# A change to a kernel

A Trainium2 kernel in raw Bass. Each change is traced through the code before it is run; then its result is given, and at the end why.

## The inputs

From the reference program:

~~~python
D_MODEL = 1024
BATCH = 1
SEQ = 256
DEPTH = 1
POOL_WIDTH = D_MODEL // 2
POOL_WINDOWS = (2, 4, 8, 16)
N_POOL_GROUPS = 4
POOL_GROUP = POOL_WIDTH // N_POOL_GROUPS
HEAD_DIM = 64
N_Q_HEADS = (D_MODEL // 2) // HEAD_DIM
N_KV_HEADS = N_Q_HEADS // 4
Q_PER_KV = N_Q_HEADS // N_KV_HEADS
ATTN_WIDTH = N_Q_HEADS * HEAD_DIM
KV_WIDTH = N_KV_HEADS * HEAD_DIM
WINDOW = 128
BLOCK = 128
N_BUCKETS = 32
MAX_DISTANCE = 128
N_EXPERTS = 32
TOP_K = 4
D_FF = D_MODEL
SWIGLU_LIMIT = 7.0
SWIGLU_ALPHA = 1.702
RMS_EPS = 1e-5
IN_WIDTH = POOL_WIDTH + ATTN_WIDTH + 2 * KV_WIDTH + 2 * D_MODEL
SPLITS = (POOL_WIDTH,
          POOL_WIDTH + ATTN_WIDTH,
          POOL_WIDTH + ATTN_WIDTH + KV_WIDTH,
          POOL_WIDTH + ATTN_WIDTH + 2 * KV_WIDTH,
          POOL_WIDTH + ATTN_WIDTH + 2 * KV_WIDTH + D_MODEL)
kernel_name = "hybrid_pool_swa_sink_moe"
_drawn_inputs = setup_inputs
def setup_inputs(seed: int = 0) -> dict:
    key = jax.random.key(seed)
    ks = jax.random.split(key, 20)
    f32 = jnp.float32
    n = lambda k, shape, s: jax.random.normal(k, shape, f32) * s
    return {
        "x": n(ks[0], (BATCH, SEQ, D_MODEL), 1.0),
        "norm1_g": 1.0 + n(ks[1], (DEPTH, D_MODEL), 0.02),
        "w_in": n(ks[2], (DEPTH, D_MODEL, IN_WIDTH), D_MODEL ** -0.5),
        "pool_w": n(ks[3], (DEPTH, N_POOL_GROUPS, POOL_GROUP, POOL_GROUP), POOL_GROUP ** -0.5),
        "pool_scale": 1.0 + n(ks[4], (DEPTH, POOL_WIDTH), 0.02),
        "w_pool_proj": n(ks[5], (DEPTH, POOL_WIDTH, D_MODEL), POOL_WIDTH ** -0.5),
        "sinks": n(ks[6], (DEPTH, N_Q_HEADS), 1.0),
        "w_attn_proj": n(ks[7], (DEPTH, ATTN_WIDTH, D_MODEL), ATTN_WIDTH ** -0.5),
        "w_out": n(ks[8], (DEPTH, D_MODEL, D_MODEL), D_MODEL ** -0.5),
        "norm2_g": 1.0 + n(ks[9], (DEPTH, D_MODEL), 0.02),
        "w_router": n(ks[10], (DEPTH, D_MODEL, N_EXPERTS), D_MODEL ** -0.5),
        "b_router": n(ks[11], (DEPTH, N_EXPERTS), 0.01),
        "w_up": n(ks[12], (DEPTH, N_EXPERTS, D_MODEL, 2 * D_FF), D_MODEL ** -0.5),
        "b_up": n(ks[13], (DEPTH, N_EXPERTS, 2 * D_FF), 0.01),
        "w_down": n(ks[14], (DEPTH, N_EXPERTS, D_FF, D_MODEL), D_FF ** -0.5),
        "b_down": n(ks[15], (DEPTH, N_EXPERTS, D_MODEL), 0.01),
        "rel_bias": n(ks[16], (N_BUCKETS, N_Q_HEADS), 0.5),
        "final_g": 1.0 + n(ks[17], (D_MODEL,), 0.02),
    }
def setup_inputs(seed=0):
    import zlib
    import numpy as np
    out = dict(_drawn_inputs(seed))
    spreads = {}
    factors = {'sinks': 2.829, 'b_up': 8.0, 'b_down': 8.0, 'final_g': 2.871}
    for name, (base, spread) in spreads.items():
        noise = np.random.default_rng([zlib.crc32(name.encode()), seed]).standard_normal(out[name].shape)
        drawn = base * np.exp(spread * noise) if base else spread * noise
        out[name] = __import__('jax').numpy.asarray(drawn.astype(out[name].dtype))
    for name, factor in factors.items():
        out[name] = (out[name] * factor).astype(out[name].dtype)
    return out
~~~

## The kernel

This version passes the check below. Parts that the changes do not touch are left out, as marked.

~~~python
import math
from contextlib import ExitStack
import numpy as np
import concourse.bass as bass
from concourse import mybir
F32 = mybir.dt.float32
I32 = mybir.dt.int32
ALU = mybir.AluOpType
ACT = mybir.ActivationFunctionType
AX = mybir.AxisListType
P = 128
D = 1024
SEQ = 256
TT = SEQ // P
KD = D // P
POOL_WIDTH = 512
POOL_WINDOWS = (2, 4, 8, 16)
NG = len(POOL_WINDOWS)
PAD = max(POOL_WINDOWS)
HEADS, KV_HEADS, HD = 8, 2, 64
ATTN_WIDTH = HEADS * HD
KW = ATTN_WIDTH // P
WINDOW = 128
N_BUCKETS, MAX_DISTANCE = 32, 128
MASKED = -1e30
E, TOP_K = 32, 4
LIMIT, ALPHA, EPS = 7.0, 1.702, 1e-5
SLOTS = P // 2
PASSES = E // 2
ROUNDS = SEQ // SLOTS - 1
LISTED = 16
NJ, CH = 4, 512
CF = CH // 2
UNRANKED = 1024.0
NEVER = -3.0e38
R = 10
SLOT = KD * CH
LANDED = 16
BIAS_PASS = 2
C_U, C_KV, C_Q, C_GP, W_POOL, C_GPA, W_ATTN, C_GA, C_GA2, W_OUT0, W_OUT1 = range(11)
# ... lines 41 to 44 left out
KK, MH = 4, 2
UP_LOADS = 2 * KK
LOADS = UP_LOADS + 2 * MH
EXPERTS_AT = MIXER_LOADS
ALL_LOADS = EXPERTS_AT + PASSES * LOADS - 1
FIRST, LAST = 0, PASSES - 1
# ... lines 51 to 71 left out
def count_landed():
    loads = [len(range(slot, MIXER_LOADS, R)) for slot in range(R)]
    at = {}
    for g, i in ORDER:
        slot = (EXPERTS_AT + position(g, i)) % R
# ... lines 77 to 80 left out
        else:
            loads[slot] += 1
            at[g, i] = slot, loads[slot]
    return at, loads
# ... lines 85 to 91 stand in the diff
         + [("pool0", "act"), ("pool1", "act")]
         + [(f"scores1_{i}", "dve") for i in range(4)] + [(f"scores0_{i}", "dve") for i in range(2)]
         + [(f"gate{j}{half}", "dve") for j in range(LAST_POOL) for half in "ab"]
         + [(f"probsT{i}", "act" if i % 2 else "dve") for i in range(6)]
         + [(f"gate{LAST_POOL}{half}", "dve") for half in "ab"] + [("attn0", "dve"), ("attn1", "dve")]
         + [(f"gate{j}{half}", "dve") for j in range(LAST_POOL + 1, PAIRS) for half in "ab"]
# ... lines 98 to 100 left out
UNIT = {name: n for n, (name, _) in enumerate(UNITS)}
# ... lines 102 to 108 left out
def bucket_map():
    dist = 2 * WINDOW - 1 - np.arange(3 * WINDOW)
    inside = (dist >= 0) & (dist < WINDOW)
    rows = np.zeros((N_BUCKETS + 1, 3 * WINDOW), np.float32)
    rows[t5_bucket(np.clip(dist, 0, None))[inside], np.flatnonzero(inside)] = 1.0
    rows[N_BUCKETS, ~inside] = MASKED
    return rows
def hybrid_block_kernel(nc, x, norm1_g, w_in, pool_w, pool_scale, w_pool_proj, sinks, w_attn_proj,
# ... lines 117 to 122 left out
    with ExitStack() as ctx:
        def sb(name, shape, dt=F32):
            return ctx.enter_context(nc.sbuf_tensor(name, shape, dt))
        def sem(name):
            return ctx.enter_context(nc.semaphore(name))
        ring = sb("ring", [P, R, SLOT])
# ... lines 129 to 131 left out
        hT = h_buf[:, :].rearrange("p (k t) -> p k t", k=KD)
# ... lines 133 to 139 left out
        mixedT = m_buf[:, :].rearrange("p (k t) -> p k t", k=KD)
# ... lines 141 to 143 left out
        pooledT = u_buf[:, 0:NG * SEQ].rearrange("p (g t) -> p g t", g=NG)
# ... lines 145 to 150 left out
        z_buf = sb("z_buf", [P, D])
        zT = z_buf[:, :].rearrange("p (g t) -> p g t", g=NG)
        attnT = z_buf[:, :].rearrange("p (k t) -> p k t", k=KW)
# ... lines 154 to 169 left out
        ones, before = row_buf[:, 0:P], row_buf[:, P:2 * P]
        rows = row_buf[:, 0:P].rearrange("p (e s) -> p e s", e=2)
# ... lines 172 to 190 left out
        gate = sb("gate", [P, TT, E])
# ... lines 192 to 201 left out
        parts = y[:, 0:SEQ]
        g1_rows = y[0:KD, CH:CH + P]
        scores1 = ring[:, 7, 0:2048].rearrange("p (h k) -> p h k", h=HEADS)
        scores0 = ring[:, 7, 2048:3072].rearrange("p (h k) -> p h k", h=HEADS)
        band = ring[:, 8, 0:2048].rearrange("p (h k) -> p h k", h=HEADS)
        xT = ring[:, 8, 2048:4096].rearrange("p (k t) -> p k t", k=KD)
        qT = ring[:, 7, 3072:4096].rearrange("p (k t) -> p k t", k=KW)
        kT = ring[:, 9, 3072:3584].rearrange("p (k t) -> p k t", k=KV_HEADS)
        vv = ring[:, 9, 3584:3840].rearrange("p (t d) -> p t d", t=TT)
        probsT1 = ring[:, 9, 0:2048].rearrange("p (h k q) -> p h k q", h=HEADS, k=2)
        probsT0 = ring[:, 9, 2048:3072].rearrange("p (h q) -> p h q", h=HEADS)
# ... lines 213 to 218 stand in the diff
        fin_g = ring[:, fin_slot, 0:D]
        full = [sem(f"slot{i}_full") for i in range(R)]
        x_loaded = [sem("x0_loaded"), sem("x1_loaded")]
        g2_loaded, g1_turned, g1_ready, w_u_begun = sem("g2_loaded"), sem("g1_turned"), sem("g1_ready"), sem("w_u_begun")
# ... lines 223 to 235 left out
        unit_done = sem("unit_done")
        emptied = {"dve": sem("emptied_by_dve"), "act": sem("emptied_by_act")}
# ... lines 238 to 243 left out
        xT_moved, w_out0_done, first_done = sem("xT_moved"), sem("w_out0_done"), sem("first_done")
        w_rt_ready, deal_ready = sem("w_rt_ready"), sem("deal_ready")
        x1T_ready, x1sq_ready, x1sq_added = sem("x1T_ready"), sem("x1sq_ready"), sem("x1sq_added")
        summed = sem("summed")
# ... lines 248 to 253 stand in the diff
        chosen_ready, gates_ready = sem("chosen_ready"), sem("gates_ready")
        extra_ready = sem("extra_ready")
        up_done, cols_done = sem("up_done"), sem("cols_done")
        glu_ready, lin_ready = sem("glu_ready"), sem("lin_ready")
# ... lines 258 to 278 left out
        def emptied_at(name):
            if name == "rstd_rows":
                return hT_ready, KD
            if name.startswith("outT"):
                return x1T_ready, int(name[4:]) + 5
            if name == "squares":
                return std_ready, 2 * TT
            n = UNIT[name]
            by = UNITS[n][1]
            return emptied[by], sum(b == by for _, b in UNITS[:n + 1])
        def load_at(n):
            return full[n % R], LANDED * (n // R + 1)
# ... lines 291 to 296 left out
        def gate_weights(j):
            at = (GATE_POOL_AT if j <= LAST_POOL else GATE_ATTN_AT) + 2 * (j % (LAST_POOL + 1)) * P
            n = W_IN_LOAD[at // CH]
            wide = CH if n != C_GA2 else CH // 2
# ... lines 301 to 306 stand in the diff
        block = ctx.enter_context(nc.Block())
        @block.sync
        def _(sp):
            def load_w_in(n, c):
                wide = min(CH, w_in_d.shape[1] - c * CH)
                sp.dma_start(ring[:, n % R, 0:KD * wide].rearrange("p (k n) -> p k n", k=KD),
                             w_in_d[:, c * CH:c * CH + wide].rearrange("(k p) n -> p k n", p=P)).then_inc(full[n % R], LANDED)
            def load_rows(n, src):
                sp.dma_start(ring[:, n % R, :].rearrange("p (k n) -> p k n", n=D),
                             src.rearrange("(k p) n -> p k n", p=P)).then_inc(full[n % R], LANDED)
            def load_expert(slot, load, pair):
                dst = ring[:, slot, :]
                if load < UP_LOADS:
                    kk, e = load // 2, load % 2
                    src = w_up_d[bass.ds(pair * 2 + e, 1)].rearrange("e (p k) n -> p (e k n)", p=P)
                    sp.dma_start(dst, src[:, kk * SLOT:(kk + 1) * SLOT]).then_inc(full[slot], LANDED)
                else:
                    m, e = (load - UP_LOADS) // 2, load % 2
                    src = w_down_d[bass.ds(pair * 2 + e, 1), m * CH:(m + 1) * CH, :].rearrange("e (p k) n -> p (e k n)", p=P)
                    sp.dma_start(dst, src).then_inc(full[slot], LANDED)
            def load_two(g, i):
# ... lines 328 to 333 left out
                sp.dma_start(ring[:, slot:slot + 2, :].rearrange("p s n -> p (s n)"), src).then_inc(full[slot], LANDED)
            def load_half(slot, g, load, h, landed):
                part = slice(h * SLOT // 2, (h + 1) * SLOT // 2)
# ... lines 337 to 343 left out
                sp.dma_start(ring[:, slot, part], src[:, part]).then_inc(landed, 16)
            def load_tail():
                src = w_down_d[2 * LAST:2 * LAST + 2, CH:2 * CH, :].rearrange("e (p k) n -> p e k n", p=P)
                pieces = [(slice(0, 2), slice(0, D)), (slice(2, 3), slice(0, D)), (slice(3, 4), slice(0, CH)), (slice(3, 4), slice(CH, D))]
                for (ks, cols), landed in zip(pieces, tail_landed):
                    for e in range(2):
                        dst = ring[:, slot_of(LAST, LOADS - 2 + e), :].rearrange("p (k n) -> p k n", n=D)
                        sp.dma_start(dst[:, ks, cols], src[:, e, ks, cols]).then_inc(landed, 16)
# ... lines 352 to 354 left out
            for h, landed in enumerate((w_u_begun, full[C_U])):
                sp.dma_start(ring[:, C_U, h * SLOT // 2:(h + 1) * SLOT // 2].rearrange("p (k n) -> p k n", n=CH), w_u[h]).then_inc(landed, 16)
# ... lines 357 to 361 left out
            sp.wait_ge(unit_done, UNIT["pool1"] + 1)
            for j in range(NJ):
                sp.dma_start(bup[j * E:(j + 1) * E, :], b_up[0][:, j * CH:(j + 1) * CH]).then_inc(bup_loaded, 16)
# ... lines 365 to 371 left out
            sp.wait_ge(unit_done, UNIT["attn1"] + 1)
# ... lines 373 to 387 left out
            for load in (2, 3, 0, 4, 6, 5, 1, 8, 9, 10):
                slot = slot_of(FIRST, load)
                sp.wait_ge(unit_done, UNIT[last_use[slot]] + 1)
# ... lines 391 to 401 left out
            for g in range(LAST - 1):
# ... lines 403 to 413 left out
                if g == FIRST:
# ... lines 415 to 428 left out
                    rows = ((g + 1, 6, (down_done, 1), up3_landed), (g + 1, UP_LOADS, (down_done, MH), down0_landed),
# ... lines 430 to 465 left out
            for t in range(TT):
                sp.wait_ge(result1_ready, t + 1)
                sp.dma_start(out_d[t][:, CH:D], result[:, t, CH:D]).then_inc(stored, 16)
            sp.wait_ge(stored, 16 * 4)
        @block.gpsimd
        def _(pool):
# ... lines 472 to 486 left out
            pool.wait_ge(*emptied_at("bias_rows"))
# ... lines 488 to 492 left out
            for step in range(NG):
                if step == 0:
                    pool.wait_ge(*emptied_at("u1"))
                else:
                    pool.wait_ge(summed, step)
                dst, far = sums[step % 2], 1 << step
                nc.gpsimd.tensor_tensor(dst[:, step:NG, PAD:], src[:, step:NG, PAD:],
                                        src[:, step:NG, PAD - far:PAD + SEQ - far], ALU.add).then_inc(summed, 1)
# ... lines 501 to 524 stand in the diff
                pool.wait_ge(cols_done, NJ)
                nc.gpsimd.tensor_scalar(acc[:, t, :].rearrange("p (q k) -> p k q", k=KD), x1r[:, t, :].rearrange("p (k q) -> p k q", k=KD),
                                        std[:, t:t + 1], None, ALU.mult).then_inc(x1_ready, 1)
            pool.wait_ge(extra_ready, 1)
            extras = pool.value_load(n_extra[0:1, 0:1], min_val=0, max_val=LISTED)
            pool.wait_ge(fin_loaded, 16)
            def scale_by_g(t):
                pool.wait_ge(added, (extras + PASSES - 1) * 4 + (t - 3))
                nc.gpsimd.tensor_tensor(result[:, t, 0:CH], acc[:, t, 0:CH], fin_g[:, 0:CH], ALU.mult).then_inc(scaled_ready, 1)
            scale_by_g(0)
            pool.wait_ge(ss_ready, TT)
            nc.gpsimd.tensor_scalar(late_bias, ss_half[:, :, 0], 1.0 / D, EPS, ALU.mult, ALU.add).then_inc(late_ready, 1)
# ... lines 537 to 539 left out
            nc.gpsimd.tensor_scalar(result[:, 0, 0:CH], result[:, 0, 0:CH], rstd[:, 0:1], None, ALU.mult).then_inc(first0_ready, 1)
        @block.scalar
        def _(act):
# ... lines 543 to 552 left out
            for t in range(TT):
                act.wait_ge(x_loaded[t], 16)
                link(nc.scalar.activation(squares[:, t, :], acc[:, t, :], ACT.Square, accum_out=ss[:, t:t + 1]))
                nc.scalar.activation(std[:, t:t + 1], ss[:, t:t + 1], ACT.Sqrt, bias=eps,
                                     scale=1.0 / D).then_inc(std_ready, 1)
            for m in range(4):
                act.wait_ge(unit_done, UNIT[f"xT{m}"] + 1)
                nc.scalar.copy(xT[:, 2 * m:2 * m + 2, :].rearrange("p k t -> p (k t)"), bank[UNIT[f"xT{m}"] % 8][:, :]).then_inc(emptied["act"], 1)
# ... lines 561 to 567 left out
            for i in range(2):
                act.wait_ge(unit_done, UNIT[f"q{i}"] + 1)
                nc.scalar.mul(qT[:, 2 * i:2 * i + 2, :].rearrange("p k (b q) -> p (k b) q", q=P),
                              bank[UNIT[f"q{i}"] % 8][:, :].rearrange("p (b q) -> p b q", q=P)[:, :, ::-1],
                              HD ** -0.5).then_inc(emptied["act"], 1)
            act.wait_ge(psc_loaded, 16)
            for i in range(2):
                act.wait_ge(unit_done, UNIT[f"pool{i}"] + 1)
# ... lines 576 to 578 left out
                ins.then_inc(emptied["act"], 1)
# ... lines 580 to 585 left out
            def gate_sigmoid(j):
                act.wait_ge(pre_ready, j + 1)
                nc.scalar.activation(pre[j % 2], pre[j % 2], ACT.Sigmoid).then_inc(sig_ready, 1)
            for j in range(LAST_POOL):
                gate_sigmoid(j)
            for i in range(1, 6, 2):
                u = UNIT[f"probsT{i}"]
                act.wait_ge(unit_done, u + 1)
                dst = probsT1[:, 2 * i:2 * i + 2] if i < 4 else probsT0[:, 4 * (i - 4):4 * (i - 4) + 4]
                dst = dst.rearrange("p h k q -> p (h k q)") if i < 4 else dst.rearrange("p h q -> p (h q)")
                nc.scalar.copy(dst, bank[u % 8][:, :]).then_inc(emptied["act"], 1)
            for j in range(LAST_POOL, PAIRS):
                gate_sigmoid(j)
            act.wait_ge(unit_done, UNIT[f"gate{PAIRS - 1}b"] + 1)
# ... lines 600 to 611 left out
            for j in range(4):
                t, half = j % 2, j // 2
# ... lines 614 to 674 left out
            for t, ready in enumerate((first0_ready, result0_ready)):
                act.wait_ge(ready, 1)
                act.dma_start(out_d[t][:, 0:CH], result[:, t, 0:CH]).then_inc(stored, 16)
        @block.tensor
        def _(pe):
            def begin(name):
                n = UNIT[name]
                if n >= 8:
                    pe.wait_ge(*emptied_at(UNITS[n - 8][0]))
# ... lines 684 to 690 left out
            nc.tensor.matmul(bank[UNIT["u0"]][:, 0:KD], g1_rows, ident[0:KD, 0:KD], start=True, stop=True).then_inc(g1_turned, 1)
            keep_warm(bank[UNIT["u1"]], 4)
            bs = [begin(f"xT{m}") for m in range(4)]
            for t in range(TT):
                pe.wait_ge(x_loaded[t], 16)
                for k in range(KD):
                    ins = nc.tensor.transpose(bs[k // 2][:, (k % 2) * SEQ + t * P:(k % 2) * SEQ + (t + 1) * P],
                                              acc[:, t, k * P:(k + 1) * P], ident[:, :])
                    if t == TT - 1 and k % 2 == 1:
                        ins.then_inc(unit_done, 1)
# ... lines 701 to 705 left out
            ins.then_inc(unit_done, 1)
            pe.wait_ge(bias_in_loaded, 32)
            b = begin("bias_rows")
            nc.tensor.matmul(b[0:HEADS, 0:3 * WINDOW], rel, bmap, start=True, stop=True).then_inc(unit_done, 1)
# ... lines 710 to 717 left out
            for k in range(KD):
                if k == 0:
                    pe.wait_ge(w_u_begun, 16)
                if k == KD // 2:
                    pe.wait_ge(*load_at(C_U))
                pe.wait_ge(hT_ready, k + 1)
                for c in range(4):
                    ins = nc.tensor.matmul(us[c // 2][:, (c % 2) * SEQ:(c % 2 + 1) * SEQ], chunk(C_U)[:, k, c * P:(c + 1) * P], hT[:, k, :],
                                           start=(k == 0 and c % 2 == 0), stop=(k == KD - 1), skip_group_check=True)
                    if k == KD - 1 and c % 2 == 1:
                        ins.then_inc(unit_done, 1)
            pe.wait_ge(*load_at(C_KV))
# ... lines 730 to 735 left out
            ins.then_inc(unit_done, 1)
            pe.wait_ge(*load_at(C_Q))
            for i in range(2):
# ... lines 739 to 741 left out
                ins.then_inc(unit_done, 1)
            pe.wait_ge(pw_loaded, 16)
            pe.wait_ge(z_ready, 1)
            for i in range(2):
                b = begin(f"pool{i}")
                for g in (2 * i, 2 * i + 1):
                    ins = nc.tensor.matmul(b[:, (g % 2) * SEQ:(g % 2 + 1) * SEQ], pwt[:, g, :], zT[:, g, :], start=True, stop=True)
                ins.then_inc(unit_done, 1)
            pe.wait_ge(*emptied_at("q1"))
            pe.wait_ge(*emptied_at("kv"))
            for blk, keys, groups in ((1, 2 * WINDOW, ((0, 1, 2, 3), (4, 5, 6, 7))), (0, WINDOW, (tuple(range(8)),))):
                for n, hs in enumerate(groups):
                    bs = [begin(f"scores{blk}_{2 * n + odd}") for odd in range(2)]
                    for at, h in enumerate(hs):
                        lo = HD * (h % 2)
                        ins = nc.tensor.matmul(bs[h % 2][:, (at // 2) * keys:(at // 2 + 1) * keys],
                                               qT[lo:lo + HD, h // 2, blk * P:(blk + 1) * P],
                                               kT[lo:lo + HD, h // 4, 0:keys], start=True, stop=True)
# ... lines 760 to 804 stand in the diff
                b = begin(f"probsT{i}")
                if i == 0:
                    pe.wait_ge(probs_ready, 1)
                for n in range(4):
# ... lines 809 to 813 left out
                ins.then_inc(unit_done, 1)
            gate_pair(LAST_POOL)
            for i in range(2):
                b = begin(f"attn{i}")
                if i == 0:
                    pe.wait_ge(*emptied_at("probsT4"))
                    pe.wait_ge(*emptied_at("probsT5"))
                for hp in (2 * i, 2 * i + 1):
                    at = (hp % 2) * SEQ
# ... lines 823 to 829 left out
                ins.then_inc(unit_done, 1)
# ... lines 831 to 837 left out
            pe.wait_ge(*load_at(W_OUT0))
            for k in range(4):
                pe.wait_ge(mixed_ready, k + 1)
# ... lines 841 to 867 left out
            def turn_back(j, ks):
                t, half = j % 2, j // 2
# ... lines 870 to 873 left out
            pe.wait_ge(*load_at(W_OUT1))
            pe.wait_ge(mixed_ready, KD)
            for c in range(KD):
# ... lines 877 to 880 left out
                ins.then_inc((first_done, unit_done)[c // 4], 1)
# ... lines 882 to 933 left out
            def turn_hid(g, m, pairs, apart=False):
# ... lines 935 to 937 left out
                for c in range(4):
                    part = hid[:, 4 * m + c::KD] if pairs else hid[:, m * CH + c:(m + 1) * CH:4]
# ... lines 940 to 1154 left out
            with pe.If(extras > 0):
                with pe.Fori(0, extras) as t:
                    def slot_load(load):
                        slot = extra_slots[load]
                        landed = LANDED_LOADS[slot]
                        pe.wait_ge(full[slot], t * (LANDED * extra_slots.count(slot))
# ... lines 1161 to 1170 left out
        def _(dve):
# ... lines 1172 to 1176 left out
            def unit(name):
                dve.wait_ge(unit_done, UNIT[name] + 1)
                return bank[UNIT[name] % 8]
            def empties(ins):
                ins.then_inc(emptied["dve"], 1)
            def invert_std(t, first):
                dve.wait_ge(std_ready, first + t + 1)
                nc.vector.reciprocal(rstd[:, t:t + 1], std[:, t:t + 1]).then_inc(rstd_ready, 1)
            dve.wait_ge(g1_turned, 1)
            nc.vector.tensor_copy(g1, bank[UNIT["u0"]][:, 0:KD]).then_inc(g1_ready, 1)
            dve.wait_ge(consts, 4)
            for t in range(TT):
                invert_std(t, 0)
                dve.wait_ge(rstd_ready, t + 1)
                nc.vector.tensor_scalar(diag[:, t, :], ident[:, :], rstd[:, t:t + 1], None, ALU.mult).then_inc(diag_ready, 1)
            dve.wait_ge(g1_ready, 1)
            b = unit("rstd_rows")
            for k in range(KD):
                dve.wait_ge(*emptied_at(f"xT{k // 2}"))
# ... lines 1196 to 1209 left out
            for i in range(2):
                b = unit(f"u{i}")
                empties(nc.vector.tensor_copy(uT[:, 2 * i:2 * i + 2, PAD:], b[:, :].rearrange("p (g t) -> p g t", g=2)))
            h_low, h_high = hT[:, 0:KD // 2, :], hT[:, KD // 2:KD, :]
            t1, t2, t3, t4 = (hT_sums[:, i] for i in range(4))
            nc.vector.tensor_tensor(t1, h_low[:, :, P:SEQ], h_low[:, :, 0:P], ALU.subtract).then_inc(hT_sums_ready, 1)
            nc.vector.tensor_tensor(t3, h_high[:, :, P:SEQ], h_low[:, :, P:SEQ], ALU.subtract).then_inc(hT_sums_ready, 1)
            dve.wait_ge(hT_sums_ready, 1)
            nc.vector.tensor_tensor(t2, h_high[:, :, P:SEQ], t1, ALU.subtract).then_inc(hT_sums_ready, 1)
            dve.wait_ge(hT_sums_ready, 3)
            nc.vector.tensor_tensor(t4, t2, h_high[:, :, 0:P], ALU.subtract).then_inc(hT_sums_ready, 1)
            b = unit("kv")
            for kv in range(KV_HEADS):
                for half in range(2):
                    nc.vector.tensor_copy(kT[half * HD:(half + 1) * HD, kv, :], b[kv * HD:(kv + 1) * HD, 0:SEQ])
            empties(nc.vector.tensor_copy(vv.rearrange("p t d -> p (t d)"), b[:, SEQ:2 * SEQ]))
            dve.wait_ge(summed, NG)
            dve.wait_ge(*emptied_at("u1"))
            for g, w in enumerate(POOL_WINDOWS):
                nc.vector.scalar_tensor_tensor(zT[:, g, :], sums[g % 2][:, g, PAD:], 1.0 / w, uT[:, g, PAD:], ALU.mult, ALU.subtract)
# ... lines 1230 to 1235 stand in the diff
                h0 = 4 * (n // 2) + n % 2
                empties(nc.vector.tensor_tensor(scores1[:, h0:h0 + 3:2, :], b[:, :].rearrange("p (h k) -> p h k", h=2),
                                                band[:, h0:h0 + 3:2, :], ALU.add))
            for n in range(2):
                b = unit(f"scores0_{n}")
                empties(nc.vector.tensor_tensor(scores0[:, n:HEADS:2, :], b[:, :].rearrange("p (h k) -> p h k", h=4),
# ... lines 1242 to 1298 stand in the diff
            nc.vector.tensor_tensor(scores0, scores0, stat[:, 4, 0, :].unsqueeze(2).broadcast_to([P, HEADS, WINDOW]), ALU.mult)
            read_second(1)
            nc.vector.tensor_tensor(scores1, scores1, stat[:, 4, 1, :].unsqueeze(2).broadcast_to([P, HEADS, 2 * WINDOW]),
                                    ALU.mult).then_inc(probs_ready, 1)
# ... lines 1303 to 1331 stand in the diff
            dve.wait_ge(router_loaded, 32)
            dve.wait_ge(g2_loaded, 16)
            nc.vector.tensor_tensor(w_rt, w_rt, g2.unsqueeze(2).broadcast_to([P, KD, E]), ALU.mult).then_inc(w_rt_ready, 1)
            nc.vector.tensor_copy(deal.rearrange("p (k q) -> p k q", k=KD), ident[:, :].rearrange("p (q k) -> p k q", k=KD)).then_inc(deal_ready, 1)
            dve.wait_ge(xT_moved, 2)
            for c in range(KD):
                b = bank[UNIT[f"outT{c % 4}"] % 8]
                if c < 4:
                    dve.wait_ge(first_done, c + 1)
                else:
                    dve.wait_ge(unit_done, UNIT[f"outT{c - 4}"] + 1)
                nc.vector.tensor_tensor(x1T[:, c, :], x1T[:, c, :], b[:, (c // 4) * SEQ:(c // 4 + 1) * SEQ], ALU.add).then_inc(x1T_ready, 1)
                if 1 <= c < KD - 1:
# ... lines 1345 to 1347 left out
                    nc.vector.tensor_tensor(sq_sum, sq_sum, x1sq[c % 2], ALU.add).then_inc(x1sq_added, 1)
                if c == 6:
                    dve.wait_ge(parts_done, 1)
                    nc.vector.tensor_copy(parts, bank[UNIT["logits"] % 8][:, 0:SEQ]).then_inc(parts_copied, 1)
# ... lines 1352 to 1359 left out
            dve.wait_ge(*emptied_at("logits"))
# ... lines 1361 to 1367 left out
            nc.vector.tensor_tensor(dist_max, logits, top[:, :, 0:1].broadcast_to([P, TT, E]), ALU.subtract).then_inc(centred, 1)
# ... lines 1369 to 1372 left out
            dve.wait_ge(*emptied_at("ranks"))
# ... lines 1374 to 1380 left out
            def build_spread(g, pair):
                two = bass.ds(pair * 2, 2)
                dve.wait_ge(pick_ready, g + 1)
                nc.vector.tensor_tensor(spread4, pick4, gate[:, :, two].unsqueeze(3).broadcast_to([P, TT, 2, SLOTS]),
                                        ALU.mult).then_inc(spread_ready, 1)
            def build_rows(pair):
                nc.vector.tensor_copy(rows, ident_e[:, bass.ds(pair * 2, 2)].unsqueeze(2).broadcast_to([P, 2, SLOTS])).then_inc(rows_ready, 1)
# ... lines 1388 to 1393 left out
            def add(q, b):
                t, n = q % 2, q // 2
                nc.vector.tensor_tensor(acc[:, t, n * CH:(n + 1) * CH], acc[:, t, n * CH:(n + 1) * CH], b[:, :], ALU.add).then_inc(added, 1)
# ... lines 1397 to 1408 left out
            def copy_y1(g, banks=down_banks):
                dve.wait_ge(down_done, g * MH + MH)
                for i in range(2):
                    part = slice(i * CF, (i + 1) * CF)
                    nc.vector.tensor_copy(y[:, CH + part.start:CH + part.stop], banks[1][:, part]).then_inc(y1_copied, 1)
# ... lines 1414 to 1461 left out
            count, code_i, round_i = extra[:, 192:193], extra[:, 208:224].bitcast(I32), extra[:, 224:240].bitcast(I32)
            nc.vector.tensor_scalar(code, ids0[:, 0:n_codes], -1.0, n_codes - UNRANKED, ALU.mult, ALU.add)
            dve.wait_ge(*emptied_at("served"))
            both = served[:, :].rearrange("p (g e) -> p g e", e=2)
            link(nc.vector.tensor_tensor(fuller, both[:, :, 0], both[:, :, 1], ALU.max))
            for r in range(ROUNDS):
                part = slice(r * PASSES, (r + 1) * PASSES)
# ... lines 1469 to 1525 left out
~~~

## The check

Each version is built for the chip and then run in the instruction-level simulator with its race detector on. The run must end, and the outputs must be finite and agree with the reference within bounds. A version can fail by a data race, a semaphore race, a deadlock, NaN or inf, wrong values, a read of memory that it has not written, or a refusal by the build. The simulator fills memory that was never written with NaN and refuses most reads of bytes that still belong to an earlier tile.

## Change 1, to the kernel above

~~~diff
--- before.py
+++ after.py
@@ -85,7 +85,7 @@
 LANDED_AT, LANDED_LOADS = count_landed()
 PAIRS = 2 * (KD // 2)
 LAST_POOL = KD // 2 - 1
-PRODUCTS = 4
+PRODUCTS = 5
 UNITS = ([(f"xT{m}", "act") for m in range(4)]
          + [("rstd_rows", "hT"), ("bias_rows", "dve")]
          + [("u0", "dve"), ("u1", "dve"), ("kv", "dve"), ("q0", "act"), ("q1", "act")]
@@ -213,6 +213,8 @@
         sums = [ring[:, 9, n * 1088:(n + 1) * 1088].rearrange("p (g t) -> p g t", g=NG) for n in range(2)]
         hT_sums = ring[:, C_U % R, 0:2048].rearrange("p (i k t) -> p i k t", i=4, k=KD // 2)
         w_sums = ring[:, C_Q % R, 0:2048].rearrange("p (i k n) -> p i k n", i=4, k=KD // 2)
+        rhs_sums = [ring[:, C_U % R, 2048 + n * D:2048 + (n + 1) * D].rearrange("p (i k t) -> p i k t", i=4, k=KW // 2) for n in range(2)]
+        proj_sums = ring[:, C_Q % R, 3072:4096].rearrange("p (i k n) -> p i k n", i=4, k=KW // 2)
         pre = [ring[:, C_Q % R, 2048 + n * CH:2048 + (n + 1) * CH] for n in range(2)]
         result = x1r
         fin_slot = ALL_LOADS % R
@@ -248,6 +250,7 @@
         z_ready, negmax_ready = sem("z_ready"), sem("negmax_ready")
         exp_ready, probs_ready = sem("exp_ready"), sem("probs_ready")
         sig_ready, mixed_ready = sem("sig_ready"), sem("mixed_ready")
+        rhs_sums_ready, mix_done = sem("rhs_sums_ready"), sem("mix_done")
         hT_sums_ready, w_sum_ready, product_done = sem("hT_sums_ready"), sem("w_sum_ready"), sem("product_done")
         sum_read, pre_ready = sem("sum_read"), sem("pre_ready")
         centred, expd_ready = sem("centred"), sem("expd_ready")
@@ -301,6 +304,13 @@
             w = ring[:, n % R, 0:KD * wide].rearrange("p (k n) -> p k n", k=KD)
             low, high = slice(0, KD // 2), slice(KD // 2, KD)
             first, second = (slice(at % CH + c * P, at % CH + (c + 1) * P) for c in range(2))
+            return n, (w[:, low, first], w[:, high, first], w[:, low, second], w[:, high, second])
+        def proj_weights(j):
+            c = 2 * (j % (LAST_POOL + 1))
+            n = W_POOL if j <= LAST_POOL else W_ATTN
+            w = ring[:, n % R, :].rearrange("p (k n) -> p k n", n=D)
+            low, high = slice(0, KW // 2), slice(KW // 2, KW)
+            first, second = slice(c * P, (c + 1) * P), slice((c + 1) * P, (c + 2) * P)
             return n, (w[:, low, first], w[:, high, first], w[:, low, second], w[:, high, second])
         def slot_of(g, i):
             return (EXPERTS_AT + position(g, i)) % R
@@ -501,24 +511,32 @@
                 src = dst
             for j in range(PAIRS):
                 n, (a11, a12, a21, a22) = gate_weights(j)
+                n_proj, (p11, p12, p21, p22) = proj_weights(j)
                 s1, s2, s3, s4 = (w_sums[:, i] for i in range(4))
+                r1, r2, r3, r4 = (proj_sums[:, i] for i in range(4))
                 if j == 0:
                     pool.wait_ge(unit_done, UNIT["q1"] + 1)
                 pool.wait_ge(*load_at(n))
                 if j >= 1:
                     pool.wait_ge(product_done, PRODUCTS * (j - 1) + 2)
                 nc.gpsimd.tensor_tensor(s1, a21, a22, ALU.add).then_inc(w_sum_ready, 1)
-                pool.wait_ge(w_sum_ready, 4 * j + 1)
+                pool.wait_ge(*load_at(n_proj))
+                nc.gpsimd.tensor_tensor(r1, p21, p22, ALU.add).then_inc(w_sum_ready, 1)
+                pool.wait_ge(w_sum_ready, 8 * j + 1)
                 if j >= 1:
                     pool.wait_ge(product_done, PRODUCTS * (j - 1) + 3)
                 nc.gpsimd.tensor_tensor(s2, s1, a11, ALU.subtract).then_inc(w_sum_ready, 1)
-                pool.wait_ge(w_sum_ready, 4 * j + 2)
+                pool.wait_ge(w_sum_ready, 8 * j + 2)
+                nc.gpsimd.tensor_tensor(r2, r1, p11, ALU.subtract).then_inc(w_sum_ready, 1)
+                pool.wait_ge(w_sum_ready, 8 * j + 4)
                 if j >= 1:
                     pool.wait_ge(product_done, PRODUCTS * (j - 1) + 4)
                 nc.gpsimd.tensor_tensor(s3, a11, a21, ALU.subtract).then_inc(w_sum_ready, 1)
+                nc.gpsimd.tensor_tensor(r3, p11, p21, ALU.subtract).then_inc(w_sum_ready, 1)
                 if j >= 1:
                     pool.wait_ge(unit_done, UNIT[f"gate{j - 1}b"] + 1)
                 nc.gpsimd.tensor_tensor(s4, a12, s2, ALU.subtract).then_inc(w_sum_ready, 1)
+                nc.gpsimd.tensor_tensor(r4, p12, r2, ALU.subtract).then_inc(w_sum_ready, 1)
             for t in range(TT):
                 pool.wait_ge(begun_copied, 1)
                 pool.wait_ge(*emptied_at("back3"))
@@ -760,45 +778,53 @@
                         if at >= len(hs) - 2:
                             ins.then_inc(unit_done, 1)
             def gate_pair(j):
-                w_load, rhs, rhs_ready = (W_POOL, pooledT, "pool1") if j <= LAST_POOL else (W_ATTN, attnT, "attn1")
-                w_proj = ring[:, w_load % R, :].rearrange("p (k n) -> p k n", n=D)
                 n, (a11, a12, a21, a22) = gate_weights(j)
+                n_proj, (p11, p12, p21, p22) = proj_weights(j)
                 s1, s2, s3, s4 = (w_sums[:, i] for i in range(4))
+                r1, r2, r3, r4 = (proj_sums[:, i] for i in range(4))
                 t1, t2, t3, t4 = (hT_sums[:, i] for i in range(4))
-                b11, b21, b22 = hT[:, 0:KD // 2, 0:P], hT[:, KD // 2:KD, 0:P], hT[:, KD // 2:KD, P:SEQ]
+                rhs, of = (pooledT, 0) if j <= LAST_POOL else (attnT, 1)
+                q1, q2, q3, q4 = (rhs_sums[of][:, i] for i in range(4))
+                low, high = slice(0, KD // 2), slice(KD // 2, KD)
+                b11, b21, b22 = hT[:, low, 0:P], hT[:, high, 0:P], hT[:, high, P:SEQ]
+                low, high = slice(0, KW // 2), slice(KW // 2, KW)
+                c11, c21, c22 = rhs[:, low, 0:P], rhs[:, high, 0:P], rhs[:, high, P:SEQ]
                 a, b = begin(f"gate{j}a"), begin(f"gate{j}b")
-                x, y_, z, v = a[:, 0:P], a[:, P:2 * P], b[:, 0:P], b[:, P:2 * P]
+                x, y_, px, py = (a[:, i * P:(i + 1) * P] for i in range(4))
+                z, v, pz, pv = (b[:, i * P:(i + 1) * P] for i in range(4))
                 def product(dst, w, rows, opens, closes=True):
-                    for k in range(KD // 2):
-                        ins = nc.tensor.matmul(dst, w[:, k, :], rows[:, k, :], start=(opens and k == 0), stop=(closes and k == KD // 2 - 1),
+                    count = w.shape[1]
+                    for k in range(count):
+                        ins = nc.tensor.matmul(dst, w[:, k, :], rows[:, k, :], start=(opens and k == 0), stop=(closes and k == count - 1),
                                                skip_group_check=True)
                     return ins
-                def project_other(dst, c):
-                    if c == 0:
-                        pe.wait_ge(*load_at(w_load))
-                        pe.wait_ge(*emptied_at(rhs_ready))
-                    for k in range(KW):
-                        ins = nc.tensor.matmul(dst, w_proj[:, k, c * P:(c + 1) * P], rhs[:, k, :], start=False, stop=(k == KW - 1),
-                                               skip_group_check=True)
-                    return ins
-                c = 2 * (j % (LAST_POOL + 1))
                 pe.wait_ge(*load_at(n))
-                product(x, a11, b11, opens=True, closes=False).then_inc(product_done, 1)
+                product(x, a11, b11, opens=True, closes=False)
+                if j in (0, LAST_POOL + 1):
+                    pe.wait_ge(*load_at(n_proj))
+                    pe.wait_ge(*emptied_at("pool1" if j == 0 else "attn1"))
+                product(px, p11, c11, opens=False, closes=False).then_inc(product_done, 1)
                 pe.wait_ge(hT_sums_ready, 4)
-                pe.wait_ge(w_sum_ready, 4 * j + 1)
-                product(z, s1, t1, opens=True).then_inc(product_done, 1)
-                product(v, a22, t4, opens=False)
+                pe.wait_ge(w_sum_ready, 8 * j + 1)
+                product(z, s1, t1, opens=True)
+                pe.wait_ge(rhs_sums_ready, 4 * (of + 1))
+                pe.wait_ge(w_sum_ready, 8 * j + 2)
+                product(pz, r1, q1, opens=False).then_inc(product_done, 1)
                 pe.wait_ge(sum_read, 2 * j + 1)
                 product(x, a12, b21, opens=False)
-                project_other(a[:, SEQ:2 * SEQ], c)
-                pe.wait_ge(w_sum_ready, 4 * j + 2)
-                product(y_, s2, t2, opens=False, closes=False).then_inc(product_done, 1)
-                project_other(b[:, SEQ:2 * SEQ], c + 1)
+                product(px, p12, c21, opens=False)
+                pe.wait_ge(w_sum_ready, 8 * j + 4)
+                product(y_, s2, t2, opens=False, closes=False)
+                product(py, r2, q2, opens=False, closes=False).then_inc(product_done, 1)
+                product(v, a22, t4, opens=False)
+                product(pv, p22, q4, opens=False)
                 pe.wait_ge(sum_read, 2 * j + 2)
-                pe.wait_ge(w_sum_ready, 4 * j + 3)
-                product(y_, s3, t3, opens=False).then_inc(product_done, 1)
-                pe.wait_ge(w_sum_ready, 4 * j + 4)
-                product(x, s4, b22, opens=True).then_inc(unit_done, 2)
+                pe.wait_ge(w_sum_ready, 8 * j + 6)
+                product(y_, s3, t3, opens=False)
+                product(py, r3, q3, opens=False).then_inc(product_done, 1)
+                pe.wait_ge(w_sum_ready, 8 * j + 8)
+                product(x, s4, b22, opens=True).then_inc(product_done, 1)
+                product(px, r4, c22, opens=True).then_inc(unit_done, 2)
             for j in range(LAST_POOL):
                 gate_pair(j)
             for i in range(6):
@@ -1230,6 +1256,17 @@
                 ins = nc.vector.tensor_tensor(head[:, g, :], sums[g % 2][:, g, PAD:2 * PAD], inv_cnt[:, g, :], ALU.mult)
             link(ins)
             nc.vector.tensor_tensor(zT[:, :, 0:PAD], head[:, :, :], uT[:, :, PAD:2 * PAD], ALU.subtract).then_inc(z_ready, 1)
+            def sum_rhs(rhs, of):
+                low, high = rhs[:, 0:KW // 2, :], rhs[:, KW // 2:KW, :]
+                q1, q2, q3, q4 = (rhs_sums[of][:, i] for i in range(4))
+                nc.vector.tensor_tensor(q1, low[:, :, P:SEQ], low[:, :, 0:P], ALU.subtract).then_inc(rhs_sums_ready, 1)
+                nc.vector.tensor_tensor(q3, high[:, :, P:SEQ], low[:, :, P:SEQ], ALU.subtract).then_inc(rhs_sums_ready, 1)
+                dve.wait_ge(rhs_sums_ready, 4 * of + 1)
+                nc.vector.tensor_tensor(q2, high[:, :, P:SEQ], q1, ALU.subtract).then_inc(rhs_sums_ready, 1)
+                dve.wait_ge(rhs_sums_ready, 4 * of + 3)
+                nc.vector.tensor_tensor(q4, q2, high[:, :, 0:P], ALU.subtract).then_inc(rhs_sums_ready, 1)
+            dve.wait_ge(*emptied_at("pool1"))
+            sum_rhs(pooledT, 0)
             dve.wait_ge(band_loaded, 16)
             for n in range(4):
                 b = unit(f"scores1_{n}")
@@ -1242,57 +1279,68 @@
                                                 band[:, n:HEADS:2, WINDOW:], ALU.add))
             def regions(j):
                 a, b = bank[UNIT[f"gate{j}a"] % 8], bank[UNIT[f"gate{j}b"] % 8]
-                return a[:, 0:P], a[:, P:2 * P], b[:, 0:P], b[:, P:2 * P]
+                return [t[:, i * P:(i + 1) * P] for t in (a, b) for i in range(4)]
+            def other(j):
+                c = 2 * (j % (LAST_POOL + 1))
+                if j <= LAST_POOL:
+                    return mixedT[:, c:c + 2, :].rearrange("p k t -> p (k t)")
+                return y[:, (j % 2) * CH:(j % 2 + 1) * CH]
             def read_first(j):
-                x, y_, z, v = regions(j)
+                x, y_, px, py, z, v, pz, pv = regions(j)
+                p, o = pre[j % 2], other(j)
                 dve.wait_ge(product_done, PRODUCTS * j + 1)
                 if j >= 2:
-                    dve.wait_ge(*emptied_at(f"gate{j - 2}b"))
-                nc.vector.tensor_copy(pre[j % 2][:, 2 * P:3 * P], x).then_inc(sum_read, 1)
+                    dve.wait_ge(mix_done, j - 1)
+                nc.vector.tensor_copy(p[:, 2 * P:3 * P], x)
+                nc.vector.tensor_copy(o[:, 2 * P:3 * P], px).then_inc(sum_read, 1)
             def read_second(j):
-                x, y_, z, v = regions(j)
-                p = pre[j % 2]
+                x, y_, px, py, z, v, pz, pv = regions(j)
+                p, o = pre[j % 2], other(j)
                 dve.wait_ge(product_done, PRODUCTS * j + 3)
                 dve.wait_ge(sum_read, 2 * j + 1)
                 nc.vector.tensor_copy(p[:, 0:P], x)
-                nc.vector.tensor_tensor(p[:, P:2 * P], p[:, 2 * P:3 * P], y_, ALU.add).then_inc(sum_read, 1)
-            def read_third(j):
-                x, y_, z, v = regions(j)
-                p = pre[j % 2]
-                dve.wait_ge(unit_done, UNIT[f"gate{j}b"] + 1)
-                dve.wait_ge(sum_read, 2 * j + 2)
+                nc.vector.tensor_tensor(p[:, P:2 * P], p[:, 2 * P:3 * P], y_, ALU.add)
+                nc.vector.tensor_copy(o[:, 0:P], px)
+                nc.vector.tensor_tensor(o[:, P:2 * P], o[:, 2 * P:3 * P], py, ALU.add).then_inc(sum_read, 1)
+            def finish(p, x, y_, z, v):
                 nc.vector.tensor_tensor(p[:, 3 * P:4 * P], p[:, 2 * P:3 * P], y_, ALU.add)
                 link(nc.vector.tensor_tensor(p[:, P:2 * P], p[:, P:2 * P], z, ALU.add))
                 nc.vector.tensor_tensor(p[:, 2 * P:3 * P], p[:, 3 * P:4 * P], v, ALU.subtract)
                 nc.vector.tensor_tensor(p[:, P:2 * P], p[:, P:2 * P], x, ALU.add)
-                nc.vector.tensor_tensor(p[:, 3 * P:4 * P], p[:, 3 * P:4 * P], z, ALU.add).then_inc(pre_ready, 1)
+                return nc.vector.tensor_tensor(p[:, 3 * P:4 * P], p[:, 3 * P:4 * P], z, ALU.add)
+            def read_third(j):
+                x, y_, px, py, z, v, pz, pv = regions(j)
+                dve.wait_ge(unit_done, UNIT[f"gate{j}b"] + 1)
+                dve.wait_ge(sum_read, 2 * j + 2)
+                finish(pre[j % 2], x, y_, z, v).then_inc(pre_ready, 1)
+            def read_other(j):
+                x, y_, px, py, z, v, pz, pv = regions(j)
+                finish(other(j), px, py, pz, pv).then_inc(emptied["dve"], 2)
             def mix(j):
                 c = 2 * (j % (LAST_POOL + 1))
-                p = pre[j % 2]
+                p, o = pre[j % 2], other(j)
+                both = mixedT[:, c:c + 2, :].rearrange("p k t -> p (k t)")
                 dve.wait_ge(sig_ready, j + 1)
-                for half in range(2):
-                    b = unit(f"gate{j}{'ab'[half]}")
-                    part = p[:, half * SEQ:(half + 1) * SEQ]
-                    if j <= LAST_POOL:
-                        empties(nc.vector.tensor_tensor(mixedT[:, c + half, :], part, b[:, SEQ:2 * SEQ], ALU.mult))
-                    else:
-                        empties(nc.vector.tensor_tensor(part, part, b[:, SEQ:2 * SEQ], ALU.mult))
-                if j > LAST_POOL:
-                    dve.wait_ge(*emptied_at(f"gate{j}b"))
-                    both = mixedT[:, c:c + 2, :].rearrange("p k t -> p (k t)")
-                    nc.vector.tensor_tensor(both, both, p, ALU.add).then_inc(mixed_ready, 2)
+                dve.wait_ge(*emptied_at(f"gate{j}b"))
+                if j <= LAST_POOL:
+                    nc.vector.tensor_tensor(both, o, p, ALU.mult).then_inc(mix_done, 1)
+                else:
+                    nc.vector.tensor_tensor(o, o, p, ALU.mult).then_inc(mix_done, 1)
+                    dve.wait_ge(mix_done, j + 1)
+                    nc.vector.tensor_tensor(both, both, o, ALU.add).then_inc(mixed_ready, 2)
             dve.wait_ge(sinks_loaded, 16)
             dve.wait_ge(*emptied_at("scores0_1"))
             read_first(0)
             nc.vector.tensor_reduce(stat[:, 0, 0, :], scores0, AX.X, ALU.max)
             link(nc.vector.tensor_reduce(stat[:, 0, 1, :], scores1, AX.X, ALU.max))
+            read_second(0)
             sink2 = snk.unsqueeze(1).broadcast_to([P, 2, HEADS])
             link(nc.vector.tensor_tensor(stat[:, 0], stat[:, 0], sink2, ALU.max))
             nc.vector.tensor_tensor(stat[:, 2], sink2, stat[:, 0], ALU.subtract)
             nc.vector.tensor_scalar(stat[:, 1], stat[:, 0], -1.0, None, ALU.mult).then_inc(negmax_ready, 1)
-            read_second(0)
             read_third(0)
             read_first(1)
+            read_other(0)
             dve.wait_ge(exp_ready, 1)
             link(nc.vector.tensor_tensor(stat[:, 3], stat[:, 3], stat[:, 2], ALU.add))
             link(nc.vector.reciprocal(stat[:, 4], stat[:, 3]))
@@ -1303,29 +1351,34 @@
             mix(0)
             read_third(1)
             read_first(2)
+            read_other(1)
             mix(1)
             read_second(2)
             read_third(2)
-            mix(2)
+            read_other(2)
             for i in range(0, 6, 2):
                 b = unit(f"probsT{i}")
                 dst = probsT1[:, 2 * i:2 * i + 2] if i < 4 else probsT0[:, 4 * (i - 4):4 * (i - 4) + 4]
                 dst = dst.rearrange("p h k q -> p (h k q)") if i < 4 else dst.rearrange("p h q -> p (h q)")
                 empties(nc.vector.tensor_copy(dst, b[:, :]))
             read_first(LAST_POOL)
+            mix(LAST_POOL - 1)
             read_second(LAST_POOL)
             read_third(LAST_POOL)
-            mix(LAST_POOL)
+            read_other(LAST_POOL)
             for i in range(2):
                 b = unit(f"attn{i}")
                 empties(nc.vector.tensor_copy(attnT[:, 2 * i:2 * i + 2, :].rearrange("p k (b q) -> p (k b) q", q=P),
                                               b[:, :].rearrange("p (b q) -> p b q", q=P)[:, :, ::-1]))
+            sum_rhs(attnT, 1)
             for j in range(LAST_POOL + 1, PAIRS):
                 read_first(j)
                 if j > LAST_POOL + 1:
-                    mix(j - 1)
+                    read_other(j - 1)
+                mix(j - 1)
                 read_second(j)
                 read_third(j)
+            read_other(PAIRS - 1)
             mix(PAIRS - 1)
             dve.wait_ge(unit_done, UNIT[f"gate{PAIRS - 1}b"] + 1)
             nc.vector.tensor_copy(x1T[:, 0:KD // 2, :], xT[:, 0:KD // 2, :]).then_inc(xT_moved, 1)
~~~

### Trace

1. Hunks, in order.
   - `PRODUCTS` goes from 4 to 5.
   - `rhs_sums` is added in ring slot 0, columns 2048:4096, and `proj_sums` in slot 2, columns 3072:4096.
   - Semaphores `rhs_sums_ready` and `mix_done` are added.
   - `proj_weights(j)` gives quarter blocks of W_POOL or W_ATTN.
   - The gpsimd loop adds r1..r4, so `w_sum_ready` rises by 8 per pair.
   - `gate_pair` computes the projection with seven block products too, in px, py, pz, pv of the same two banks.
   - DVE gains `sum_rhs(pooledT, 0)`.
   - `regions`, `read_*`, `finish`, `other` and `mix` are rewritten. Projections land in `mixedT` or in `y`.
   - The order of the DVE calls changes, and `sum_rhs(attnT, 1)` is added after the attn copies.

2. Space inside the slots. SLOT = 8*512 = 4096. `rhs_sums` n=0 covers 2048:3072 and n=1 covers 3072:4096, each 4*2*128 = 1024 elements. `hT_sums` holds 0:2048. In slot 2, `w_sums` is 0:2048, `pre` is 2048:3072 and `proj_sums` is 3072:4096. Nothing overlaps. Slot 0 is refilled by W_OUT1 (10 % 10 = 0); its wait is left out. `hT_sums` already lives there until the last gate, so the printed lines show no new exposure.

3. gpsimd counts. Pair j increments in the order s1, r1, s2, r2, s3, r3, s4, r4, giving 8j+1 to 8j+8. PE waits 8j+1 for s1, 8j+2 for r1, 8j+4 for s2 and r2, 8j+6 for s3 and r3, 8j+8 for s4 and r4. Internal reads: s2 waits 8j+1, r2 waits 8j+2, and s4 and r4 come after the 8j+4 wait. All match.

4. Can gpsimd overwrite a sum still being read? PE's `product_done` increments come after px (5j+1), pz (5j+2), py with r2 (5j+3), py with r3 (5j+4) and x with s4 (5j+5). At j=1, s1 and r1 wait for 2, s2 and r2 for 3, s3 and r3 for 4, and s4 and r4 for `unit_done` of gate0b. At j=7 the values are 32, 33, 34. Each value follows the last matmul that reads the buffer.

5. Written-bits in bank a. x opens with start=True and clears the bank's bits. px with start=False finds clear bits and overwrites. x and px then accumulate a12 and p12; y_ and py begin on clear columns. After the second read, y_ and py accumulate on set bits. Then x opens again and px opens again; each clears bits only, and y_ and py get no further matmul. Bank b opens with z; pz, v and pv each start on clear columns. The Trainium skill's PSUM page says that start clears bits, not data, so the final x survives px's start.

6. Bank conflicts. `read_first` waits 5j+1. PE then writes only bank b until `sum_read` 2j+1, which the px copy raises after the x copy. `read_second` waits 5j+3, while PE writes v and pv in bank b and waits 2j+2. `read_third` and `read_other` follow `unit_done`. No two engines meet in a bank.

7. Bank release. `read_other(j)` raises `emptied["dve"]` by 2. The DVE sequence is gates 0, 1, 2, probsT0, 2, 4, gate3, attn0, attn1, gates 4 to 7, the order of UNITS. With gate0a at X, gate3a = X+12 waits for gate2a at X+4, emptied by `read_other(2)` before the probsT copies. No cycle appears. PE's gate0 wait on `rhs_sums_ready` 4 is met by DVE work placed before the scores.

8. Reuse of `pre` and `other`. `read_first(j)` waits `mix_done` j-1. For j=3 that is 2, so mix(1) has read pre[1]. For j=4 it is 3, after mix(2), issued before `read_second(3)`. For j=5 it is 4, after mix(3) in the previous trip. For j=6, y[:, 0:512] was last read by mix(4)'s add; j=5's later waits, up to `sum_read` 12 in `read_third(5)`, follow it on DVE. Inside `finish`, the reread of p[:, 3P:4P] comes after `link`. In `mix`, the wait for `mix_done` j+1 separates the multiply from the add.

9. Who writes the inputs of `sum_rhs`? For `pooledT`, ACT writes them and `dve.wait_ge(*emptied_at("pool1"))` stands directly before the call. The q chain inside waits 4*of+1 for q1 and 4*of+3 for q2, and both match.

10. For `attnT` the writer is DVE itself: `empties(nc.vector.tensor_copy(attnT[:, 2 * i:2 * i + 2, :]...` for i=0 and 1, then at once `sum_rhs(attnT, 1)`. Its first instruction reads `low`, attnT k 0:2, from the attn0 copy. Its second computes q3 from `high`, k 2:4, from the attn1 copy, and `low`. Is there a wait on `emptied["dve"]` between? The function opens with slices and goes straight to the tensor_tensor of q1. The first wait inside, `rhs_sums_ready` 4*1+1 = 5, stands after q3.

11. Could another chain order it? `unit("attn1")` waits for PE's attn1 matmuls. Those need probsT4 and probsT5 and, through `begin`, the unit eight earlier (attn1 = X+15, so X+7 = probsT1, emptied by ACT). None depends on the attn0 copy. The attn1 copy has no waiter on DVE before q3. PE waits for attn1 to be emptied, but on its own queue.

12. Does issue order on the Vector queue suffice? The Trainium skill's VectorE page says that the DRAIN does not make a same-engine read-after-write safe and that the compiler treats such a read as needing a semaphore. It also reports that one intervening op removed the stale read on silicon, and one op does stand between each copy and its reader. The unchanged code nevertheless waits on this engine for such pairs: `dve.wait_ge(*emptied_at("u1"))` before zT, `emptied_at("scores0_1")` before the reduces, and `link` around `stat`. A detector that goes by semaphores sees attnT k 2:4 written and then read with nothing ordering them.

13. Other places. `other(4)` to `other(7)` write `y`. `parts` is written later, behind `mixed_ready` and the outT units, and `g1_rows` is read at the start, before `g1_turned`. `mixedT` is now written earlier, at `read_first(0)`; aliases of `m_buf` are left out, so nothing is concluded. The recombination is the same as the already used fp32 one, so values should stay within bounds.

14. Forecast. Counts, banks and deadlock freedom hold. The remaining fault is the unordered DVE write and read of `attnT` at `sum_rhs(attnT, 1)`, present on every schedule because no semaphore covers it. A data race report is expected. The residual doubt is whether the detector accepts an intervening Vector instruction as order.

Verdict before the run: it fails with a data race (chance of passing: 13 in 100).

### Result

The version failed with a data race.

~~~text
RaceCondition: Single-core race (core 0)
READ(z_buf) without proper synchronization with prior op WRITE(z_buf) which is DVE instruction #133, but this READ is only synchronized with DVE instructions through #129.
Prior Instruction I-5039 : DVE TensorCopy wait:S[unit_done]>=34 out=[dt.float32@z_buf_set:[[1024, 128], [1, 512]]] in=[dt.float32@bank1_set+127:[[512, 128], [128, 4], [-1, 128]]]  update:S[emptied_by_dve]++1
Current Instruction I-5042 : DVE TensorTensor out=[dt.float32@ring_set+3072:[[40960, 128], [1, 256]]] in=[dt.float32@z_buf_set+128:[[1024, 128], [256, 2], [1, 128]], dt.float32@z_buf_set:[[1024, 128], [256, 2], [1, 128]]] op=AluOpType.subtract  update:S[rhs_sums_ready]++1
~~~

## Trying a fix

Step 10 found this fault. I-5039 is the attn0 copy writing `z_buf` columns 0:512; I-5042 is q1 of `sum_rhs(attnT, 1)`. DVE is #133 there, synchronized through #129. q3 also reads the attn1 copy, so one wait for `emptied_at("attn1")` must precede both.

~~~diff
--- before.py
+++ after.py
@@ -1371,4 +1371,5 @@
                 empties(nc.vector.tensor_copy(attnT[:, 2 * i:2 * i + 2, :].rearrange("p k (b q) -> p (k b) q", q=P),
                                               b[:, :].rearrange("p (b q) -> p b q", q=P)[:, :, ::-1]))
+            dve.wait_ge(*emptied_at("attn1"))
             sum_rhs(attnT, 1)
             for j in range(LAST_POOL + 1, PAIRS):
~~~

The attn1 copy's increment comes after the attn0 copy on the same queue, so the wait covers both writes before q1 and q3. All Vector increments up to attn1 are already issued, with gate3 released by `read_other(LAST_POOL)`, so no deadlock arises and no count changes. The remaining risk is a second fault in pairs 4 to 7, in the reuse of `y`, or in an alias or refill among the left-out lines. Chance of passing: 84 in 100.

The patched version passed the check.

The run confirms that one wait for both attn copies clears the report with no deadlock or wrong values behind it, in the simulator; the patched version was not run on a chip. The patch cures both pairs and keeps the whole change. It also holds q1 until the attn1 copy is done; q1 itself needs only the attn0 copy, while q3, the next instruction on the queue, needs both.

## Why change 1 failed

The deciding rule comes from the message and from the Trainium skill's VectorE page: queue order does not make a same-engine read-after-write safe. Before the change only PE read `attnT`, behind `pe.wait_ge(*emptied_at(rhs_ready))`, and a wait on PE's queue does not by itself order a reader on DVE; before q1 or q3 DVE waits for nothing that PE signals after it, directly or through another engine.

On a chip the harm is unclear. That page measured that one intervening DVE op removes the stale read, and one op stands between each copy and its first reader. That is a measurement rather than a guarantee, and this kernel was not run there.

The trace in hindsight. The forecast was right. Step 10 decided it, and steps 11 and 12 then ruled out a chain through PE and plain queue order. Step 12 describes the k 2:4 pair; the message names k 0:2, which step 10 had also listed. The result settles the doubt in step 14: the detector does not accept an intervening Vector instruction as order. The patched version also bears out the counts and the absence of a deadlock in steps 3 to 8, in the simulator. Steps 2 and 13 left slot refills and the aliases of `m_buf` open because the lines are left out; the run of the patched version reported no fault there.

To carry over. When a new consumer of a buffer is placed on the engine that writes it, check for a wait or an explicit drain on that engine, between the last write and the first read, that implies the write has completed. A wait that protected readers on another engine does not cover it by itself.
